# A change to a kernel

A Trainium2 kernel in raw Bass. Each change is traced through the code before it is run; then its result is given, and at the end why.

## The inputs

From the reference program:

~~~python
D_MODEL = 1024
BATCH = 1
SEQ = 1024
DEPTH = 1
DEC_BATCH = 1
DEC_SEQ = 256
PAST_LEN = 128
F32 = jnp.float32
HEAD_DIM = 64
MIX_WIDTH = D_MODEL
N_HEADS_A = MIX_WIDTH // (2 * HEAD_DIM)
WIDTH_A = N_HEADS_A * HEAD_DIM
N_HEADS_B = MIX_WIDTH // (2 * HEAD_DIM)
N_KV_B = N_HEADS_B // 4
WIDTH_B = N_HEADS_B * HEAD_DIM
KV_WIDTH_B = N_KV_B * HEAD_DIM
IN_COLS = 3 * WIDTH_A + WIDTH_B + 2 * KV_WIDTH_B
SPLITS = (WIDTH_A, 2 * WIDTH_A, 3 * WIDTH_A, 3 * WIDTH_A + WIDTH_B, 3 * WIDTH_A + WIDTH_B + KV_WIDTH_B)
DILATED_PATTERNS = ((128, 1), (512, 4), (2048, 16))
ROPE_THETA = 500000.0
ROPE_DIMS_A = HEAD_DIM // 4
AXIAL_THETA = 10000.0
GRID_W = 64
Q_BLOCK = 128
N_GROUPS = 4
EXPERTS_PER_GROUP = 8
N_EXPERTS = N_GROUPS * EXPERTS_PER_GROUP
TOP_K_IN_GROUP = 2
D_EXPERT = D_MODEL // 2
MOE_BLOCK = 128
EPS = 1e-6
NEG = -1e30
kernel_name = 'hybrid_dilated_axial_hmoe_encoder'
_drawn_inputs = setup_inputs
def setup_inputs(seed: int = 0) -> dict:
    key = jax.random.key(seed)
    ks = jax.random.split(key, 26)
    D = D_MODEL
    nrm = jax.random.normal
    return {
        'x_prompt': nrm(ks[0], (BATCH, SEQ, D), F32),
        'x_sample': nrm(ks[1], (DEC_BATCH, DEC_SEQ, D), F32),
        'c_prompt': nrm(ks[2], (BATCH, D), F32),
        'c_sample': nrm(ks[3], (DEC_BATCH, D), F32),
        'ln1_g': 1.0 + 0.05 * nrm(ks[4], (DEPTH, D), F32),
        'ln2_g': 1.0 + 0.05 * nrm(ks[5], (DEPTH, D), F32),
        'w_ada': 0.5 * D ** -0.5 * nrm(ks[6], (DEPTH, D, 6 * D), F32),
        'b_ada': 0.02 * nrm(ks[7], (DEPTH, 6 * D), F32),
        'w_in': D ** -0.5 * nrm(ks[8], (DEPTH, D, IN_COLS), F32),
        'w_out': MIX_WIDTH ** -0.5 * nrm(ks[9], (DEPTH, MIX_WIDTH, D), F32),
        'qn_g': 1.0 + 0.05 * nrm(ks[10], (DEPTH, HEAD_DIM), F32),
        'kn_g': 1.0 + 0.05 * nrm(ks[11], (DEPTH, HEAD_DIM), F32),
        'on_a_g': 1.0 + 0.05 * nrm(ks[12], (DEPTH, WIDTH_A), F32),
        'on_b_g': 1.0 + 0.05 * nrm(ks[13], (DEPTH, WIDTH_B), F32),
        'w_rg': D ** -0.5 * nrm(ks[14], (DEPTH, D, N_GROUPS), F32),
        'b_rg': 0.01 * nrm(ks[15], (DEPTH, N_GROUPS), F32),
        'w_re': D ** -0.5 * nrm(ks[16], (DEPTH, D, N_EXPERTS), F32),
        'b_re': 0.01 * nrm(ks[17], (DEPTH, N_EXPERTS), F32),
        'w1': D ** -0.5 * nrm(ks[18], (DEPTH, N_EXPERTS, D, D_EXPERT), F32),
        'w3': D ** -0.5 * nrm(ks[19], (DEPTH, N_EXPERTS, D, D_EXPERT), F32),
        'w2': D_EXPERT ** -0.5 * nrm(ks[20], (DEPTH, N_EXPERTS, D_EXPERT, D), F32),
        'lnf_g': 1.0 + 0.05 * nrm(ks[21], (D,), F32),
        'w_adaf': 0.5 * D ** -0.5 * nrm(ks[22], (D, 2 * D), F32),
        'b_adaf': 0.02 * nrm(ks[23], (2 * D,), F32),
    }
def setup_inputs(seed=0):
    import zlib
    import numpy as np
    out = dict(_drawn_inputs(seed))
    spreads = {}
    factors = {'ln1_g': 4.974,
     'ln2_g': 3.299,
     'qn_g': 8.0,
     'kn_g': 8.0,
     'on_a_g': 4.43,
     'on_b_g': 4.625,
     'b_rg': 37.895,
     'b_re': 8.0}
    for name, (base, spread) in spreads.items():
        noise = np.random.default_rng([zlib.crc32(name.encode()), seed]).standard_normal(out[name].shape)
        drawn = base * np.exp(spread * noise) if base else spread * noise
        out[name] = jnp.asarray(drawn.astype(out[name].dtype))
    for name, factor in factors.items():
        out[name] = (out[name] * factor).astype(out[name].dtype)
    return out
~~~

## The kernel

This version passes the check below. Parts that the changes do not touch are left out, as marked.

~~~python
from contextlib import ExitStack
import numpy as np
import concourse.bass as bass
from concourse import mybir
F32 = mybir.dt.float32
F32R = mybir.dt.float32r
BF16 = mybir.dt.bfloat16
I32 = mybir.dt.int32
ALU = mybir.AluOpType
ACT = mybir.ActivationFunctionType
AX = mybir.AxisListType
P = 128
D = 1024
KC = D // P
# ... lines 15 to 18 left out
HD = 64
NHA = NHB = 8
# ... lines 21 to 24 left out
EPS = 1e-6
NG, EPG, NE, FE = 4, 8, 32, 512
# ... lines 27 to 31 left out
WIN = 256
NOV = (2 * T) // P - 1
NBLK = NE + NOV
NRAW, NEXTRA = 12, 8
BLOCKS = [(0, 512), (512, 1024), (1024, 1536), (1536, 2048), (2048, 2304)]
class Steps:
    def __init__(self, eng, sem):
        self.eng, self.sem, self.base, self.n = eng, sem, 0, 0
    def did(self, ins):
        ins.then_inc(self.sem, 1)
        self.n += 1
    def wait(self):
        self.eng.wait_ge(self.sem, self.base + self.n)
# ... lines 45 to 50 left out
class Memory:
# ... lines 52 to 63 left out
    def sb(self, name, shape, dt=F32):
        return self.ctx.enter_context(self.nc.sbuf_tensor(f"{self.prefix}_{name}", shape, dt))
    def ps(self, name, shape=(P, 512), dt=F32):
        return self.ctx.enter_context(self.nc.psum_tensor(f"{self.prefix}_{name}", list(shape), dt))
    def sem(self, name):
        self.owned.append(self.nc.alloc_semaphore(f"{self.prefix}_{name}"))
        return self.owned[-1]
    def sems(self, name, n):
        return [self.sem(f"{name}{i}") for i in range(n)]
def make_identity(nc, eng, ident, sem):
    eng.memset(ident[:], 0.0).then_inc(sem, 1)
    eng.wait_ge(sem, 1)
    eng.affine_select(out=ident[:], in_=ident[:], compare_op=ALU.not_equal, fill=1.0, base=0,
                      pattern=[[-1, P]], channel_multiplier=1).then_inc(sem, 1)
def stage_modulation(nc, retired, w_hi, w_lo, cT, first, x_all, c_all, w_ada, b_ada, ln1_g, w_in, rope_tab, qn_g, kn_g, mods):
# ... lines 79 to 86 stand in the diff
        c_sb, norm_w, row = first.sh1[0:2, :], first.a1[0:2, :], first.x[0:2]
        ident = m.sb("ident", [2, 2])
# ... lines 89 to 97 stand in the diff
            k, half = divmod(n, 2)
            cols = slice(half * WHALF, (half + 1) * WHALF)
            eng.wait_ge(hi_ready, n + 1)
            eng.tensor_tensor(w_lo[:, k, cols], ring[:, (NC + n) % NR, :], w_hi[:, k, cols].bitcast(F32), ALU.subtract).then_inc(made, 1)
        block = m.block()
        @block.sync
        def _(sp):
            sp.dma_start(c_sb[:], c_all).then_inc(c_loaded, 16)
            for n in range(NC + NWC):
# ... lines 107 to 116 stand in the diff
                             ).then_inc(ring_loaded[n % NR], 16)
            sp.wait_ge(row_stored, 32)
            first.load_tiles(sp, x_all, rope_tab, qn_g, kn_g)
            first.load_mods(sp, mods, 0)
        @block.gpsimd
        def _(pool):
            for v in range(NV):
                pool.dma_start(row[:, v, :], b_ada[v * D:(v + 1) * D].unsqueeze(0).to_broadcast([2, D])).then_inc(bias_loaded[v], 16)
            pool.dma_start(norm_w[:], ln1_g[:].unsqueeze(0).to_broadcast([2, D])).then_inc(norm_w_loaded, 16)
            pool.memset(ident[:], 0.0).then_inc(id_made, 1)
            pool.wait_ge(id_made, 1)
            pool.affine_select(out=ident[:], in_=ident[:], compare_op=ALU.not_equal, fill=1.0, base=0,
# ... lines 129 to 139 stand in the diff
            act.activation(c_sb[:], c_sb[:], ACT.Silu).then_inc(silued, 1)
            for n in range(NWC):
                k, half = divmod(n, 2)
# ... lines 143 to 155 stand in the diff
                    dve.wait_ge(bias_loaded[v], 16)
                    dve.tensor_tensor(row[:, v, :], row[:, v, :], pm[v][:], ALU.add).then_inc(row_ready, 1)
                if n == ROW_AT:
                    dve.wait_ge(row_ready, 2)
                    dve.wait_ge(norm_w_loaded, 16)
# ... lines 161 to 166 stand in the diff
            pe.wait_ge(id_made, 2)
            for k in range(KC):
                mm = pe.transpose(pc[:, 2 * k:2 * k + 2], c_sb[:, k:D:KC], ident[:])
            mm.then_inc(cT_ready, 1)
            pe.wait_ge(cT_copied, 1)
            for n in range(NC):
                v, k = divmod(n, KC)
                pe.wait_ge(ring_loaded[n % NR], 16 * (n // NR + 1))
                for j in range(D // HALF):
                    mm = pe.matmul(pm[v][:, j * HALF:(j + 1) * HALF], cT[:, 2 * k:2 * k + 2], ring[:, n % NR, j * HALF:(j + 1) * HALF],
                                   start=(k == 0), stop=(k == KC - 1))
                mm.then_inc(ring_used, 1)
class First:
    def __init__(self, m):
        self.x, self.rope = m.sb("x", [P, 2, D]), m.sb("rope", [P, 2, 160])
# ... lines 182 to 187 stand in the diff
            sp.dma_start(self.rope[:, t, :], rope_tab[t * P:(t + 1) * P, :]).then_inc(self.rope_loaded[t], 16)
        sp.dma_start(self.gqk[:, 0, :], qn_g[:].unsqueeze(0).to_broadcast([P, HD])).then_inc(self.mods_loaded, 16)
        sp.dma_start(self.gqk[:, 1, :], kn_g[:].unsqueeze(0).to_broadcast([P, HD])).then_inc(self.mods_loaded, 16)
    def load_mods(self, sp, mods, s):
        sp.dma_start(self.sh1[:], mods[s, 0, :].unsqueeze(0).to_broadcast([P, D])).then_inc(self.mods_loaded, 16)
        sp.dma_start(self.a1[:], mods[s, 1, :].unsqueeze(0).to_broadcast([P, D])).then_inc(self.mods_loaded, 16)
def stage_projection(nc, retired, w_hi, w_lo, cT, first, x_all, mods, rope_tab, w_ada, b_ada, w_adaf, b_adaf, ln2_g, lnf_g, q_dram, k_dram, v_dram):
    CW, KS, NR = 256, 4, 2
    with ExitStack() as ctx:
        m = Memory(nc, ctx, "prj", retired)
        x, rope, a1, sh1, gqk = first.x, first.rope, first.a1, first.sh1, first.gqk
        x_loaded, rope_loaded, mods_loaded = first.x_loaded, first.rope_loaded, first.mods_loaded
# ... lines 200 to 204 left out
        ident = m.sb("ident", [P, P])
        ss, ms, rstd = m.sb("ss", [P, 2]), m.sb("ms", [P, 2]), m.sb("rstd", [P, 2])
        ss8, ms8, rs8 = m.sb("ss8", [P, 8]), m.sb("ms8", [P, 8]), m.sb("rs8", [P, 8])
        neghalf, eps = m.sb("neghalf", [P, 8]), m.sb("eps", [P, 8])
        tp = m.ps("tp", (P, D))
        pp = [m.ps(f"pp{n}") for n in range(4)]
        names = ("const_made", "ss_ready", "ms_ready", "rstd_ready", "h_mul", "h_ready", "tp_ready",
                 "hi_ready", "hT_ready", "reduced", "ms8_ready", "rs8_ready", "dve_own")
        (const_made, ss_ready, ms_ready, rstd_ready, h_mul, h_ready, tp_ready, hi_ready, hT_ready, reduced,
         ms8_ready, rs8_ready, dve_own) = (m.sem(n) for n in names)
# ... lines 215 to 218 left out
        PLACE = (slice(0, 512), slice(512, 1024), None, slice(1024, 1536), slice(1536, 1792))
        vectors = [(w_ada, b_ada, v * D, {4: ln2_g}.get(v)) for v in range(2, 6)] + [(w_adaf, b_adaf, 0, None), (w_adaf, b_adaf, D, lnf_g)]
        PARTS = [(v, part) for v in range(len(vectors)) for part in range(D // CW)]
        SCALED = [i for i, (v, _) in enumerate(PARTS) if vectors[v][3] is not None]
        NSLOT = len(PARTS) * KC // KS
        ring = m.sb("ring", [P, NR, KS, CW])
        row, norm_w = m.sb("row", [2, 2, CW]), m.sb("norm_w", [2, CW])
        pm = [m.ps(f"pm{i}", (P, HALF)) for i in range(2)]
        PLACES = [(t, n) for t in range(NT) for n in ((3, 4, 0, 1, 2) if t == LAST else (0, 1, 2, 3, 4))]
        PLACE_OF = {place: g for g, place in enumerate(PLACES)}
        ring_loaded, bias_loaded = m.sems("ring_loaded", NR), m.sems("bias_loaded", 2)
        ring_used, scaled, norm_w_loaded, row_stored = (
            m.sem(n) for n in ("ring_used", "scaled", "norm_w_loaded", "row_stored"))
        moved = m.sb("moved", [2, CW])
        group_added, group_moved = m.sem("group_added"), m.sem("group_moved")
# ... lines 234 to 241 left out
        def _(sp):
            def load_x(t, b):
                sp.dma_start(x[:, b, :], x_all[bass.ts(t, P), :]).then_inc(x_loaded[b], 16)
            def load_rope(t, b):
                sp.dma_start(rope[:, b, :], rope_tab[bass.ts(t, P), :]).then_inc(rope_loaded[b], 16)
            def load_ring(i):
# ... lines 248 to 250 left out
                if i >= NR:
                    sp.wait_ge(ring_used, i - NR + 1)
                sp.dma_start(ring[:, i % NR], w.rearrange("(p k) n -> p k n", k=KC)[:, c * KS:(c + 1) * KS, c0 + col * CW:c0 + (col + 1) * CW]
                             ).then_inc(ring_loaded[i % NR], 16)
            def load_bias(i):
# ... lines 256 to 258 left out
                if i >= 2:
                    sp.wait_ge(row_stored, 16 * (i - 1))
                sp.dma_start(row[:, i % 2, :], b[cols].unsqueeze(0).to_broadcast([2, CW])).then_inc(bias_loaded[i % 2], 16)
                if i in SCALED:
                    if SCALED.index(i):
                        sp.wait_ge(scaled, SCALED.index(i))
                    sp.dma_start(norm_w[:], norm[part * CW:(part + 1) * CW].unsqueeze(0).to_broadcast([2, CW])).then_inc(norm_w_loaded, 16)
            def store_row(i):
                v, part = PARTS[i]
                if i in SCALED:
                    sp.wait_ge(scaled, SCALED.index(i) + 1)
                else:
                    sp.wait_ge(group_added, KS * (i + 1))
                sp.dma_start(mods[:, 2 + v, part * CW:(part + 1) * CW], row[:, i % 2, :]).then_inc(row_stored, 16)
            for i in range(NR):
                load_ring(i)
            load_bias(0)
            load_bias(1)
# ... lines 277 to 283 stand in the diff
                    first.load_mods(sp, mods, 1)
                for n in order(last):
                    slot = PLACE_OF[t, n]
                    if slot % 2 and slot + 2 < NSLOT:
                        load_ring(slot + 1)
                        load_ring(slot + 2)
                    if slot >= 2 and slot % 2 == 0 and slot <= NSLOT:
                        store_row(slot // 2 - 1)
# ... lines 292 to 303 left out
                    rows = values[:].rearrange("p h d -> p (h d)") if n == 2 else stage[:, PLACE[n]]
                    sp.dma_start(dst[bass.ts(t, P), c:c + w], rows).then_inc(stored[n], 16)
                if not peeled or t + 2 < NT:
# ... lines 307 to 311 left out
            sp.wait_ge(row_stored, 16 * len(PARTS))
        @block.gpsimd
        def _(pool):
            pool.memset(neghalf[:], -0.5)
            pool.memset(eps[:], EPS)
            pool.memset(values[:], 1.0)
            make_identity(nc, pool, ident, const_made)
            def rstd_of(t, b):
                pool.wait_ge(ss_ready, t + 1)
# ... lines 321 to 327 stand in the diff
                for j in range(2):
                    w = (8, NKVB)[j]
                    pool.wait_ge(reduced, 2 * t + j + 1)
                    pool.tensor_tensor(ms8[:, 0:w], ss8[:, 0:w], eps[:, 0:w], ALU.add).then_inc(ms8_ready, 1)
                    pool.wait_ge(ms8_ready, 2 * t + j + 1)
                    pool.tensor_tensor(rs8[:, 0:w], ms8[:, 0:w], neghalf[:, 0:w], ALU.pow).then_inc(rs8_ready, 1)
            tiles(pool, body)
        @block.scalar
        def _(act):
            def square(t, b, u):
                act.wait_ge(x_loaded[b], (u + 1) * 16)
                if not isinstance(t, int) or t:
                    act.wait_ge(tp_ready, t)
                act.activation(h[:], x[:, b, :], ACT.Square, scale=D ** -0.5, accum_out=ss[:, b:b + 1]).then_inc(ss_ready, 1)
            def split_hi(t, b):
# ... lines 343 to 349 stand in the diff
                    square(t + 1, 1 - b, u + b)
                for n in order(last):
                    lo, hi = BLOCKS[n]
                    act.wait_ge(proj_ready[n], t + 1)
                    act.wait_ge(stored[n], (t + 1) * (16 if n < 4 else 32))
                    if n == 2:
                        act.copy(values[:, :, 0:HD], pp[PLACE_OF[t, n] % 4][:].rearrange("p (h d) -> p h d", d=HD)).then_inc(copied[n], 1)
                    else:
                        act.copy(stage[:, PLACE[n]], pp[PLACE_OF[t, n] % 4][:, 0:hi - lo]).then_inc(copied[n], 1)
                    if n >= 3:
                        w = (512, 128)[n - 3]
                        act.wait_ge(staged[7 - n], t + 1)
                        act.activation(sq[:, 0:w], pp[PLACE_OF[t, n] % 4][:, 0:w], ACT.Square, scale=HD ** -0.5).then_inc(squared[n], 1)
                    if n == 2 and not last:
                        split_hi(t + 1, 1 - b)
            for n in range(5):
                act.sem_inc(stored[n], 16 if n < 4 else 32)
            act.sem_inc(staged[4], 1)
            tiles(act, body)
        @block.vector
        def _(dve):
            own = Steps(dve, dve_own)
            def make_h(t, b, u, s):
                dve.wait_ge(rstd_ready, t + 1)
                dve.wait_ge(mods_loaded, 64 + 32 * s)
                dve.scalar_tensor_tensor(out=h[:], in0=x[:, b, :], scalar=rstd[:, b:b + 1], in1=a1[:], op0=ALU.mult,
                                         op1=ALU.mult).then_inc(h_mul, 1)
                dve.wait_ge(h_mul, t + 1)
                dve.tensor_tensor(h[:], h[:], sh1[:], ALU.add).then_inc(h_ready, 1)
            def split_lo(t, b):
                dve.wait_ge(hi_ready, t + 1)
                dve.tensor_tensor(hT_lo[:, b].rearrange("p k t -> p (k t)"), tp[:],
                                  hT_hi[:, b].rearrange("p k t -> p (k t)").bitcast(F32), ALU.subtract).then_inc(hT_ready, 1)
            def rope_a(t, b, u, n, last):
# ... lines 384 to 390 left out
                dve.tensor_tensor(a, v[:, :, 0:16], cos, ALU.mult)
                dve.tensor_tensor(c[:, :, 0:8], v[:, :, 8:16], sin[:, :, 0:8], ALU.mult)
                own.did(dve.tensor_tensor(c[:, :, 8:16], v[:, :, 0:8], sin[:, :, 8:16], ALU.mult))
                own.wait()
                dve.tensor_tensor(v[:, :, 0:16], a, c, ALU.add).then_inc(staged[n], 1)
            def norm_b(t, b, u, n, last):
# ... lines 397 to 402 left out
                dve.tensor_reduce(ss8[:, 0:H], sq[:, 0:W].rearrange("p (h d) -> p h d", d=HD), AX.X, ALU.add).then_inc(reduced, 1)
                dve.wait_ge(rs8_ready, 2 * t + j + 1)
                dve.wait_ge(staged[3 if j else 4 if last else 1], t + 1)
                own.did(dve.tensor_tensor(v3, v3, rs8[:, 0:H].unsqueeze(2).to_broadcast([P, H, HD]), ALU.mult))
                own.wait()
                own.did(dve.tensor_tensor(v3, v3, gqk[:, j, :].unsqueeze(1).to_broadcast([P, H, HD]), ALU.mult))
# ... lines 409 to 413 left out
                dve.tensor_tensor(t1[:, 0:W].rearrange("p (h d) -> p h d", d=HD), v3, cos, ALU.mult)
                for c in range(2):
                    step = dve.tensor_tensor(s5[:, :, :, c, :], v5[:, :, :, 1 - c, :],
                                             sin[:, :, c, :].unsqueeze(1).to_broadcast([P, H, 2, 16]), ALU.mult)
                own.did(step)
                own.wait()
                dve.tensor_tensor(v, t1[:, 0:W], sq[:, 0:W], ALU.add).then_inc(staged[n], 1)
            def take_row(i):
                dve.wait_ge(ring_used, (i + 1) * KC // KS)
                dve.wait_ge(bias_loaded[i % 2], 16 * (i // 2 + 1))
                r = row[:, i % 2, :]
                dve.tensor_tensor(r, r, pm[i % 2][0:2, 0:CW], ALU.add).then_inc(group_added, 1)
                for j in range(1, KS):
                    dve.wait_ge(group_added, KS * i + j)
                    dve.tensor_copy(moved[:], pm[i % 2][32 * j:32 * j + 2, 0:CW]).then_inc(group_moved, 1)
                    dve.wait_ge(group_moved, (KS - 1) * i + j)
                    dve.tensor_tensor(r, r, moved[:], ALU.add).then_inc(group_added, 1)
                if i in SCALED:
# ... lines 432 to 438 stand in the diff
                    make_h(t + 1, 1 - b, u + b, s_next)
                for n in order(last):
                    slot = PLACE_OF[t, n]
                    if slot and slot % 2 == 0 and slot <= NSLOT:
                        take_row(slot // 2 - 1)
                    if n != 2:
                        (norm_b if n >= 3 else rope_a)(t, b, u, n, last)
                    elif not last:
                        split_lo(t + 1, 1 - b)
            tiles(dve, body)
        @block.tensor
        def _(pe):
            def transposes(t):
                pe.wait_ge(h_ready, t + 1)
# ... lines 453 to 459 stand in the diff
                    return
                part, c = divmod(i, KC // KS)
                pe.wait_ge(ring_loaded[i % NR], 16 * (i // NR + 1))
                if part >= 2 and c == 0:
                    pe.wait_ge(group_added, KS * (part - 1))
                for k in range(KS):
                    j = 2 * (c * KS + k)
                    mm = pe.matmul(pm[part % 2][32 * k:32 * k + 32, 0:CW], cT[:, j:j + 32], ring[:, i % NR, k, :], start=(c == 0), stop=(c == 1))
# ... lines 468 to 470 left out
            for n in range(5):
                pe.sem_inc(bank_read[n], 1)
# ... lines 473 to 491 left out
class Ahead:
    def __init__(self, m):
        self.raw, self.ident = m.sb("raw", [P, NRAW, D]), m.sb("ident", [P, P])
        self.gain = m.sb("gain", [P, KC])
        self.raw_loaded, self.w_loaded = m.sems("raw_loaded", NRAW), m.sems("w_loaded", KC)
        self.o_loaded, self.x_loaded, self.gain_loaded = m.sems("o_loaded", 2), m.sems("x_loaded", 2), m.sem("gain_loaded")
    def load_weights(self, sp, w_out, on_a_g, on_b_g, x_all):
# ... lines 499 to 503 left out
        for t in range(2):
            sp.dma_start(self.raw[:, KC + 2 + t, :], x_all[t * P:(t + 1) * P, :]).then_inc(self.x_loaded[t], 16)
# ... lines 506 to 508 left out
def stage_dilated(nc, retired, ahead, kT_b, kL_b, v2_b, parts_b, qT_b, ident_f, ident, fold, q_dram, k_dram, v_dram, count_tab, branches, y_dram):
# ... lines 510 to 516 left out
    with ExitStack() as ctx:
# ... lines 518 to 532 left out
        tp = [m.ps(f"tp{i}") for i in range(2)]
        op = [m.ps(f"op{i}") for i in range(2)]
        gp = [m.ps(f"gp{i}") for i in range(2)]
        names = ("id_made", "id_ready", "zeros_made", "pads_made", "zeros_stored", "counts_loaded", "v_loaded", "kv_loaded",
                 "qb_loaded", "k_hi", "q_hi", "k_lo", "q_lo", "b_hi", "b_lo", "turned", "turn_kept", "scores_ready", "masked",
                 "exped", "tp_ready", "pT_kept", "pv_ready", "o_kept")
        (id_made, id_ready, zeros_made, pads_made, zeros_stored, counts_loaded, v_loaded, kv_loaded, qb_loaded, k_hi, q_hi,
         k_lo, q_lo, b_hi, b_lo, turned, turn_kept, scores_ready, masked, exped, tp_ready, pT_kept, pv_ready, o_kept
         ) = (m.sem(n) for n in names)
# ... lines 542 to 556 left out
        def _(sp):
# ... lines 558 to 578 left out
            for h in range(NHA):
# ... lines 580 to 596 left out
                if 1 <= h < NHA - 1:
                    if h == 1:
                        sp.wait_ge(zeros_made, 1)
                    first, end = NE + (h - 1) * NOV // (NHA - 2), NE + h * NOV // (NHA - 2)
                    sp.dma_start(y_dram[first * P:end * P, :].rearrange("(p b) (r d) -> p (b r) d", p=P, d=WIN),
                                 zeros[:].unsqueeze(1).to_broadcast([P, (end - first) * D // WIN, WIN])).then_inc(zeros_stored, 16)
# ... lines 603 to 633 left out
        def _(act):
# ... lines 635 to 685 left out
            def exp(n):
                h, i = divmod(n, STEPS)
                act.wait_ge(masked, n + 1)
                if n >= 2:
                    act.wait_ge(tp_ready, n - 1)
                for x in range(2):
                    step = act.activation(prob[:, n % 2, x, :], s[:, n % 2, x, :], ACT.Exp, bias=ob[:, h % 2, i, x, HD + 1:BW], scale=-1.0)
# ... lines 693 to 701 left out
            for n in range(LAST):
# ... lines 703 to 713 left out
                if i == 4:
                    if h + 2 < NHA:
                        split_hi(h + 2)
                    elif h + 2 == NHA:
                        split_hi_b(0)
        @block.vector
        def _(dve):
            dve.wait_ge(id_made, 2)
            dve.tensor_copy(ident[:], ident_f[:]).then_inc(id_ready, 1)
            dve.tensor_tensor(fold[:], ident_f[:, 0:HD], ident_f[:, HD:P], ALU.add).then_inc(id_ready, 1)
# ... lines 724 to 727 left out
            def mask(n):
# ... lines 729 to 736 left out
                for x in range(2):
                    if i == NT0:
                        table = 5 + x
                    elif x == 0:
# ... lines 741 to 743 left out
                    step = dve.tensor_tensor_reduce(s[:, n % 2, x, :], sc[n % 2][:, x * WIN:(x + 1) * WIN], counts[:, table, :], -SCALE, 3e38,
                                                    ALU.add, ALU.min, ob[:, h % 2, i, x, HD + 1:BW])
                step.then_inc(masked, 1)
            def keep_pT(n):
                dve.wait_ge(tp_ready, n + 1)
                if n >= 2:
                    dve.wait_ge(pv_ready, n - 1)
                dve.tensor_copy(pT[:, n % 2].rearrange("p c t -> p (c t)"), tp[n % 2][:]).then_inc(pT_kept, 1)
# ... lines 752 to 766 left out
        def _(pe):
            def turn(h, i):
# ... lines 769 to 773 left out
                for t in range(w):
                    if what == 2:
                        src = parts_q[:, h % 2, t0 + t].rearrange("p a d -> p (a d)")
                    elif what == 0:
# ... lines 778 to 780 left out
                    mm = pe.transpose(gp[n % 2][:, t * P:(t + 1) * P].bitcast(F32R), src, ident[:])
                mm.then_inc(turned, 1)
            def turn_b(i):
# ... lines 784 to 787 left out
                for j in range(4):
# ... lines 789 to 791 left out
                    elif what == "k":
# ... lines 793 to 795 left out
                    mm = pe.transpose(gp[n % 2][:, j * P:(j + 1) * P].bitcast(F32R), src, ident[:])
                mm.then_inc(turned, 1)
            def scores(n):
# ... lines 799 to 804 left out
                for x in range(2):
                    near_keys = slice(SAMPLE, SAMPLE + WIN) if i == NT0 else slice(i * P, i * P + WIN)
                    hi, lo = kT[:, b, near_keys], kL[:, b, near_keys]
                    if i == NT0:
                        rows = slice(S0 + x * P, S0 + (x + 1) * P)
                    elif x == 0:
                        rows = slice(i * P, (i + 1) * P)
                    else:
                        g, c = divmod(i, 4)
                        rows = slice(g * 512 + c, (g + 1) * 512, 4)
                        hi, lo = far_k[:, b, c, :], far_l[:, b, c, :]
                    out = sc[n % 2][:, x * WIN:(x + 1) * WIN]
                    pe.matmul(out, qT[:, b, rows], hi, start=True, stop=False)
                    mm = pe.matmul(out, qT[:, b, rows], lo, start=False, stop=True)
                mm.then_inc(scores_ready, 1)
            def p_transposes(n):
# ... lines 821 to 823 left out
                for j in range(4):
                    mm = pe.transpose(tp[n % 2][:, j * P:(j + 1) * P], prob[:, n % 2, j // 2, (j % 2) * P:(j % 2 + 1) * P], ident_f[:])
                mm.then_inc(tp_ready, 1)
            def values(n):
# ... lines 828 to 834 left out
                for x in range(2):
                    c = (2 * (n % 3) + x) * VW
                    for j in range(2):
                        if i == NT0:
                            v = v_sam[:, j, h, :]
                        elif x == 0:
# ... lines 841 to 865 left out
def stage_grouped(nc, retired, ahead, w_out, on_a_g, on_b_g, x_all, kT, kL, v2, parts0, qT0, ident_f, ident, fold, q_dram, branches, o_dram):
    near_dram, far_dram = branches
    G = NHB // NKVB
    TILES = (0, 1, 2, NT0, 3, 4, NT0 + 1, 5, 6, 7)
    MAIN = [tile < NT0 for tile in TILES]
    UNITS = [(t, kv) for t in range(NT) for kv in range(NKVB)]
    STEPS = [(u, hh) for u, (t, _) in enumerate(UNITS) for hh in (range(G) if MAIN[t] else (None,))]
# ... lines 873 to 881 left out
    with ExitStack() as ctx:
# ... lines 883 to 893 left out
        zero, neghalf = m.sb("zero", [P, 1]), m.sb("neghalf", [P, 1])
        osq, mso, rso = m.sb("osq", [P, WA]), m.sb("mso", [P, 2]), m.sb("rso", [P, 2])
        sc = [m.ps(f"sc{i}", (P, S0)) for i in range(2)]
        tp = [m.ps(f"tp{i}") for i in range(2)]
# ... lines 898 to 900 left out
        (consts, mso_ready, rso_ready, normed, q_hi, q_lo, used, qT_kept, scores_ready, masked, exped, pv_ready, oT_kept, rden_ready,
         o_ready, gapped, weighted, summed, rsum_ready, merged, lowest) = (m.sem(n) for n in names)
        tp_ready, hi_kept, lo_kept = m.sems("tp_ready", 2), m.sems("hi_kept", 2), m.sems("lo_kept", 2)
# ... lines 904 to 921 left out
        def _(sp):
            def load_q(t):
                sp.dma_start(q[:, t % 2, :], q_dram[TILES[t] * P:(TILES[t] + 1) * P, WA:2 * WA]).then_inc(q_loaded[t % 2], 16)
            def load_branches(t):
                rows = slice(TILES[t] * P, (TILES[t] + 1) * P)
                sp.dma_start(near[:, t % 2], near_dram[rows]).then_inc(parts_loaded[t % 2], 16)
                if MAIN[t]:
                    sp.dma_start(far[:, t % 2], far_dram[rows]).then_inc(parts_loaded[t % 2], 16)
# ... lines 930 to 954 left out
        def _(pool):
            pool.memset(zero[:], 0.0).then_inc(consts, 1)
            pool.memset(neghalf[:], -0.5).then_inc(consts, 1)
# ... lines 958 to 965 left out
            def join(t):
# ... lines 967 to 972 left out
                pool.tensor_tensor(near[:, b, :, 0:VW], near[:, b, :, 0:VW], far[:, b, :, 0:VW], ALU.add).then_inc(summed, 1)
            def divide(t):
# ... lines 975 to 978 left out
                pool.tensor_tensor(o[:, b, 0, :].rearrange("p (h d) -> p h d", d=HD), near[:, b, :, 0:HD],
                                   rsum[:].unsqueeze(2).to_broadcast([P, NHA, HD]), ALU.mult).then_inc(merged, 1)
            def norm_o(t, g):
                n = 2 * t + g + 1
                pool.wait_ge(mso_ready, n)
                pool.tensor_tensor(rso[:, g:g + 1], mso[:, g:g + 1], neghalf[:], ALU.pow).then_inc(rso_ready, 1)
                pool.wait_ge(rso_ready, n)
                pool.tensor_scalar(o[:, t % 2, g, :], o[:, t % 2, g, :], rso[:, g:g + 1], None, ALU.mult).then_inc(normed, 1)
# ... lines 987 to 1000 left out
        def _(act):
            def exp(n):
                u, hh = STEPS[n]
                act.wait_ge(masked, n + 1)
                if n >= 2:
                    act.wait_ge(tp_ready[1], n - 1)
                if hh is not None:
                    act.activation(prob[:, n % 2, :], s[:, n % 2, :], ACT.Exp, bias=neg_max[:, u % 2, hh:hh + 1], scale=-1.0,
                                   accum_out=den[:, u % 4, hh:hh + 1]).then_inc(exped, 1)
                    return
                for j in range(G):
                    c = slice(j * S1, (j + 1) * S1)
                    step = act.activation(prob[:, n % 2, c], s[:, n % 2, c], ACT.Exp, bias=neg_max[:, u % 2, j:j + 1], scale=-1.0,
                                          accum_out=den[:, u % 4, j:j + 1])
                step.then_inc(exped, 1)
            def keep_hi(n):
                u, hh = STEPS[n]
                for half in range(2):
                    act.wait_ge(tp_ready[half], n + 1)
# ... lines 1020 to 1051 left out
        def _(dve):
# ... lines 1053 to 1076 left out
            def take_o(u):
# ... lines 1078 to 1082 left out
                dve.tensor_tensor(o[:, t % 2, 1, kv * G * HD:(kv + 1) * G * HD].rearrange("p (h d) -> p h d", d=HD),
                                  gp[:, 0:G * HD].rearrange("p (h d) -> p h d", d=HD),
                                  rden[:, u % 2, :].unsqueeze(2).to_broadcast([P, G, HD]), ALU.mult).then_inc(o_ready, 1)
# ... lines 1086 to 1143 left out
        def _(pe):
# ... lines 1145 to 1162 left out
            def p_transposes(n):
                pe.wait_ge(exped, n + 1)
                c = NT0 // 2
                for half in range(2):
# ... lines 1167 to 1170 left out
                    mm.then_inc(tp_ready[half], 1)
# ... lines 1172 to 1224 left out
def stage_output(nc, retired, ahead, w1, w3, logits, o_dram, x_all, mods, w_rg, b_rg, w_re, b_re,
                 x1, h2_dram):
    NL = NG + NE
    with ExitStack() as ctx:
        m = Memory(nc, ctx, "out", retired)
        w_hi, w_lo = m.sb("w_hi", [P, KC, D], F32R), m.sb("w_lo", [P, KC, D], F32R)
        ring, ring_loaded, gain, ident = ahead.raw, ahead.raw_loaded, ahead.gain, ahead.ident
        raw_loaded, o_loaded, x_loaded, gain_loaded = ahead.w_loaded, ahead.o_loaded, ahead.x_loaded, ahead.gain_loaded
# ... lines 1233 to 1238 left out
        ss, ms, rstd = m.sb("ss", [P, 1]), m.sb("ms", [P, 1]), m.sb("rstd", [P, 1])
        neghalf, eps = m.sb("neghalf", [P, 1]), m.sb("eps", [P, 1])
        tp, tp2 = m.ps("tp", (P, D)), m.ps("tp2", (P, D))
# ... lines 1242 to 1246 left out
        (consts, w_consts, hi_ready, lo_ready, mods_loaded, tp_ready, oT_hi_ready, oT_ready, gated, x1_ready, ss_ready,
         ms_ready, rstd_ready, h2_mul, h2_ready, tp2_ready, h2T_ready, logits_ready, logits_kept, carried,
         h2_stored
         ) = (m.sem(n) for n in names)
# ... lines 1251 to 1263 left out
        def _(sp):
            def load(t, b):
                sp.dma_start(o[:, b, :], o_dram[bass.ts(t, P), :]).then_inc(o_loaded[b], 16)
                sp.dma_start(x[:, b, :], x_all[bass.ts(t, P), :]).then_inc(x_loaded[b], 16)
            def load_mods(s):
                for dst, v in ((g1, 2), (sh2, 3), (a2, 4)):
                    sp.dma_start(dst[:], mods[s, v, :].unsqueeze(0).to_broadcast([P, D])).then_inc(mods_loaded, 16)
# ... lines 1271 to 1275 left out
            def body(t, b, u, s):
                if not isinstance(t, int) or t + 2 < NT:
                    sp.wait_ge(x1_ready, t + 1)
                    sp.sem_inc(carried, 1)
# ... lines 1280 to 1285 left out
            sp.wait_ge(lo_ready, 2 * KC)
            sp.wait_ge(tp_ready, NT)
# ... lines 1288 to 1294 left out
        def _(pool):
            pool.memset(neghalf[:], -0.5).then_inc(consts, 1)
            pool.memset(eps[:], EPS).then_inc(consts, 1)
            pool.wait_ge(consts, 2)
            def body(t, b, u, s):
                pool.wait_ge(ss_ready, t + 1)
                pool.tensor_tensor(ms[:], ss[:], eps[:], ALU.add).then_inc(ms_ready, 1)
                pool.wait_ge(ms_ready, t + 1)
                pool.tensor_tensor(rstd[:], ms[:], neghalf[:], ALU.pow).then_inc(rstd_ready, 1)
            tiles(pool, body)
        @block.scalar
        def _(act):
            act.wait_ge(gain_loaded, 32)
            act.sem_inc(h2_stored, 16)
            def weights_hi(i):
# ... lines 1310 to 1312 left out
                act.activation(w_hi[:, k, cols], wraw[:, k, cols], ACT.Copy, scale=gain[:, k:k + 1]).then_inc(hi_ready, 1)
            def split_hi(t, b):
                act.wait_ge(tp_ready, t + 1)
# ... lines 1316 to 1429 left out
def stage_route(nc, retired, extra, extra_loaded, xg, x_loaded, h2_dram, w2, w3, logits, gates, slots, tokens, overflow):
# ... lines 1431 to 1433 left out
    with ExitStack() as ctx:
# ... lines 1435 to 1443 left out
        rows = m.sb("rows", [P, 2], I32)
# ... lines 1445 to 1455 left out
        before = m.sb("before", [P, NT + 1, NE], BF16)
# ... lines 1457 to 1463 left out
        tp = m.ps("tp")
# ... lines 1465 to 1492 left out
        def _(sp):
            for n in range(NEXTRA):
                w, k = (w2[0], FE // P) if n < NEXTRA // 2 else (w3[1], KC)
                rows = slice(n, n + 1) if n < NEXTRA // 2 else slice(2 * n - NEXTRA, 2 * n - NEXTRA + 2)
# ... lines 1497 to 1603 left out
def stage_experts(nc, retired, xg, x_loaded, ident, raw, raw_loaded, extra, extra_loaded, tokens, overflow, h2_dram, w1, w3, w2, y_dram):
    FC = FE // P
    CH, NSPL = D, 6
    with ExitStack() as ctx:
        m = Memory(nc, ctx, "exp", retired)
        w_hi, w_lo = m.sb("w_hi", [P, NSPL, CH], F32R), m.sb("w_lo", [P, NSPL, CH], F32R)
        rows = m.sb("rows", [P, 2], I32)
# ... lines 1611 to 1615 left out
        py, txp = m.ps("py", (P, D)), m.ps("txp", (P, D))
# ... lines 1617 to 1647 left out
        def first(e):
# ... lines 1649 to 1917 left out
def stage_combine(nc, retired, raw, ident, gates, slots, x1, y_dram, mods, out):
    NY, NM, AHEAD = 3, 3, 4
    with ExitStack() as ctx:
# ... lines 1921 to 1924 left out
        ms, rstd, neghalf = m.sb("ms", [P, 2]), m.sb("rstd", [P, 2]), m.sb("neghalf", [P, 1])
# ... lines 1926 to 1928 left out
        (eps_made, half_made, gate_ready, mixed, gated, x2_ready, ms_ready, rstd_ready, scaled, res_ready) = (m.sem(n) for n in names)
# ... lines 1930 to 2025 left out
def hybrid_encoder_kernel(nc, x_all, c_all, ln1_g, ln2_g, w_ada, b_ada, w_in, w_out, qn_g, kn_g, on_a_g, on_b_g,
# ... lines 2027 to 2029 left out
    mods = scratch("mods", (2, 8, D))
# ... lines 2031 to 2035 left out
    with ExitStack() as ctx:
        m = Memory(nc, ctx, "in", retired)
        w_hi, w_lo = m.sb("w_hi", [P, KC, IN_COLS], F32R), m.sb("w_lo", [P, KC, IN_COLS], F32R)
        cT, first = m.sb("cT", [P, 2 * KC + 32]), First(m)
# ... lines 2040 to 2044 left out
    with ExitStack() as ctx:
# ... lines 2046 to 2048 left out
        ident_f, ident, fold = ahead.ident, m.sb("ident", [P, P], F32R), m.sb("fold", [P, HD])
        stage_dilated(nc, retired, ahead, kT, kL, v2, partsB, qTB, ident_f, ident, fold, q, k, v, count_tab, branches, y)
        stage_grouped(nc, retired, ahead, w_out, on_a_g, on_b_g, x_all, kT, kL, v2, partsB, qTB, ident_f, ident, fold, q, branches, o)
    with ExitStack() as ctx:
# ... lines 2053 to 2057 left out
        with ExitStack() as ring_ctx:
# ... lines 2059 to 2063 left out
            xg, x_loaded = beside.sb("xg", [P, 2, D]), beside.sems("x_loaded", 2)
# ... lines 2065 to 2076 left out
    for S in (S0, S1):
# ... lines 2078 to 2083 left out
def count_table():
# ... lines 2085 to 2087 left out
    key, row = np.arange(WIN)[None, :], np.arange(P)[:, None]
# ... lines 2089 to 2116 left out
~~~

## The check

Each version is built for the chip and then run in the instruction-level simulator with its race detector on. The run must end, and the outputs must be finite and agree with the reference within bounds. A version can fail by a data race, a semaphore race, a deadlock, NaN or inf, wrong values, a read of memory that it has not written, or a refusal by the build. The simulator fills memory that was never written with NaN and refuses most reads of bytes that still belong to an earlier tile.

## Change 1, to the kernel above

~~~diff
--- before.py
+++ after.py
@@ -79,8 +79,7 @@
     NR = 10
     WHALF = IN_COLS // 2
     NV, NC, NWC = 2, 2 * KC, 2 * KC
-    ON_POOL, ROW_AT = (1, 4, 7, 10), 6
-    ON_DVE = [n for n in range(NWC) if n not in ON_POOL]
+    ROW_AT, SQUARE_AT = 6, 13
     with ExitStack() as ctx:
         m = Memory(nc, ctx, "mod", retired)
         ring = m.sb("ring", [P, NR, WHALF])
@@ -89,9 +88,9 @@
         pc = m.ps("pc")
         pm = [m.ps(f"pm{i}", [2, D]) for i in range(2)]
         names = ("c_loaded", "silued", "id_made", "cT_ready", "cT_copied", "ring_used", "hi_ready", "lo_ready", "row_ready",
-                 "scaled", "norm_w_loaded", "row_stored", "pad_made", "pool_lo")
+                 "scaled", "norm_w_loaded", "row_stored", "pad_made", "ss_made", "ms_made", "rstd_made", "h_mul", "small_made")
         (c_loaded, silued, id_made, cT_ready, cT_copied, ring_used, hi_ready, lo_ready, row_ready,
-         scaled, norm_w_loaded, row_stored, pad_made, pool_lo) = (m.sem(n) for n in names)
+         scaled, norm_w_loaded, row_stored, pad_made, ss_made, ms_made, rstd_made, h_mul, small_made) = (m.sem(n) for n in names)
         ring_loaded = m.sems("ring_loaded", NR)
         bias_loaded = m.sems("bias_loaded", 2)
         def split_low(eng, n, made):
@@ -107,10 +106,8 @@
                 if n >= NR:
                     if n - NR < NC:
                         sp.wait_ge(ring_used, n - NR + 1)
-                    elif n - NR - NC in ON_POOL:
-                        sp.wait_ge(pool_lo, ON_POOL.index(n - NR - NC) + 1)
                     else:
-                        sp.wait_ge(lo_ready, ON_DVE.index(n - NR - NC) + 1)
+                        sp.wait_ge(lo_ready, n - NR - NC + 1)
                 k, v = (n % KC, n // KC) if n < NC else divmod(n - NC, 2)
                 w, width = (w_ada, D) if n < NC else (w_in, WHALF)
                 sp.dma_start(ring[:, n % NR, 0:width], w.rearrange("(p k) n -> p k n", k=KC)[:, k, v * width:(v + 1) * width]
@@ -129,11 +126,15 @@
                                pattern=[[-1, 2]], channel_multiplier=1).then_inc(id_made, 1)
             pool.wait_ge(row_ready, 1)
             pool.dma_start(mods[:, 0, :], row[:, 0, :]).then_inc(row_stored, 16)
-            for i, n in enumerate(ON_POOL):
-                if i == 2:
-                    pool.wait_ge(scaled, 1)
-                    pool.dma_start(mods[:, 1, :], row[:, 1, :]).then_inc(row_stored, 16)
-                split_low(pool, n, pool_lo)
+            pool.memset(first.eps[:], EPS).then_inc(small_made, 1)
+            pool.memset(first.neghalf[:], -0.5).then_inc(small_made, 1)
+            pool.wait_ge(scaled, 1)
+            pool.dma_start(mods[:, 1, :], row[:, 1, :]).then_inc(row_stored, 16)
+            pool.wait_ge(small_made, 2)
+            pool.wait_ge(ss_made, 1)
+            pool.tensor_tensor(first.ms[:], first.ss[:], first.eps[:], ALU.add).then_inc(ms_made, 1)
+            pool.wait_ge(ms_made, 1)
+            pool.tensor_tensor(first.rstd[:], first.ms[:], first.neghalf[:], ALU.pow).then_inc(rstd_made, 1)
         @block.scalar
         def _(act):
             act.wait_ge(c_loaded, 16)
@@ -143,13 +144,18 @@
                 i = NC + n
                 act.wait_ge(ring_loaded[i % NR], 16 * (i // NR + 1))
                 act.copy(w_hi[:, k, half * WHALF:(half + 1) * WHALF], ring[:, i % NR, :]).then_inc(hi_ready, 1)
+                if n == SQUARE_AT:
+                    act.wait_ge(first.x_loaded[0], 16)
+                    act.wait_ge(lo_ready, NWC - NR + 1)
+                    act.activation(ring[:, (NC + NWC - NR) % NR, 0:D], first.x[:, 0, :], ACT.Square, scale=D ** -0.5, accum_out=first.ss[:]
+                                   ).then_inc(ss_made, 1)
         @block.vector
         def _(dve):
             dve.memset(cT[:], 0.0).then_inc(pad_made, 1)
             dve.wait_ge(pad_made, 1)
             dve.wait_ge(cT_ready, 1)
             dve.tensor_copy(cT[:, 0:2 * KC], pc[:, 0:2 * KC]).then_inc(cT_copied, 1)
-            for n in ON_DVE:
+            for n in range(NWC):
                 if n in (0, ROW_AT):
                     v = n // ROW_AT
                     dve.wait_ge(ring_used, (v + 1) * KC)
@@ -161,6 +167,12 @@
                     dve.scalar_tensor_tensor(out=row[:, 1, :], in0=row[:, 1, :], scalar=1.0, in1=norm_w[:], op0=ALU.add, op1=ALU.mult
                                              ).then_inc(scaled, 1)
                 split_low(dve, n, lo_ready)
+            x0 = first.x[:, 0, :]
+            dve.wait_ge(rstd_made, 1)
+            dve.wait_ge(first.mods_loaded, 64)
+            dve.scalar_tensor_tensor(out=x0, in0=x0, scalar=first.rstd[:], in1=first.a1[:], op0=ALU.mult, op1=ALU.mult).then_inc(h_mul, 1)
+            dve.wait_ge(h_mul, 1)
+            dve.tensor_tensor(x0, x0, first.sh1[:], ALU.add)
         @block.tensor
         def _(pe):
             pe.wait_ge(silued, 1)
@@ -182,6 +194,8 @@
         self.a1, self.sh1, self.gqk = m.sb("a1", [P, D]), m.sb("sh1", [P, D]), m.sb("gqk", [P, 2, HD])
         self.x_loaded, self.rope_loaded = m.sems("x_loaded", 2), m.sems("rope_loaded", 2)
         self.mods_loaded = m.sem("mods_loaded")
+        small = m.sb("small", [P, 8])
+        self.ss, self.ms, self.rstd, self.eps, self.neghalf = (small[:, i:i + 1] for i in range(5))
     def load_tiles(self, sp, x_all, rope_tab, qn_g, kn_g):
         for t in range(2):
             sp.dma_start(self.x[:, t, :], x_all[t * P:(t + 1) * P, :]).then_inc(self.x_loaded[t], 16)
@@ -277,7 +291,10 @@
             def body(t, b, u, s_next, last):
                 peeled = isinstance(t, int)
                 if not peeled or t + 2 < NT:
-                    sp.wait_ge(h_ready, t + 1)
+                    if peeled and t == 0:
+                        sp.wait_ge(tp_ready, 1)
+                    else:
+                        sp.wait_ge(h_ready, t + 1)
                     load_x(t + 2, b)
                 if peeled and t == NT0 - 2:
                     sp.wait_ge(h_ready, NT0)
@@ -321,7 +338,8 @@
                 pool.tensor_tensor(ms[:, b:b + 1], ss[:, b:b + 1], eps[:, 0:1], ALU.add).then_inc(ms_ready, 1)
                 pool.wait_ge(ms_ready, t + 1)
                 pool.tensor_tensor(rstd[:, b:b + 1], ms[:, b:b + 1], neghalf[:, 0:1], ALU.pow).then_inc(rstd_ready, 1)
-            rstd_of(0, 0)
+            pool.sem_inc(ms_ready, 1)
+            pool.sem_inc(rstd_ready, 1)
             def body(t, b, u, s_next, last):
                 if not last:
                     rstd_of(t + 1, 1 - b)
@@ -343,7 +361,7 @@
                 act.wait_ge(tp_ready, t + 1)
                 act.copy(hT_hi[:, b].rearrange("p k t -> p (k t)")[:, 0:HALF], tp[:, 0:HALF])
                 act.copy(hT_hi[:, b].rearrange("p k t -> p (k t)")[:, HALF:D], tp[:, HALF:D]).then_inc(hi_ready, 1)
-            square(0, 0, 0)
+            act.sem_inc(ss_ready, 1)
             split_hi(0, 0)
             def body(t, b, u, s_next, last):
                 if not last:
@@ -432,7 +450,8 @@
                     dve.wait_ge(group_added, KS * (i + 1))
                     dve.wait_ge(norm_w_loaded, 16 * (SCALED.index(i) + 1))
                     dve.scalar_tensor_tensor(out=r, in0=r, scalar=1.0, in1=norm_w[:], op0=ALU.add, op1=ALU.mult).then_inc(scaled, 1)
-            make_h(0, 0, 0, 0)
+            dve.sem_inc(h_mul, 1)
+            dve.sem_inc(h_ready, 1)
             split_lo(0, 0)
             def body(t, b, u, s_next, last):
                 if not last:
@@ -453,7 +472,8 @@
                 if not isinstance(t, int) or t:
                     pe.wait_ge(hT_ready, t)
                 for k in range(KC):
-                    mm = pe.transpose(tp[:, k * P:(k + 1) * P], h[:, k:D:KC], ident[:])
+                    rows = h[:, k:D:KC] if t else x[:, 0, k:D:KC]
+                    mm = pe.transpose(tp[:, k * P:(k + 1) * P], rows, ident[:])
                 mm.then_inc(tp_ready, 1)
             def modulate(i):
                 if i >= NSLOT:
~~~

### Trace

1. The diff, hunk by hunk.
- Constants: `ON_POOL` and `ON_DVE` go; `SQUARE_AT = 13` comes.
- Semaphores: `pool_lo` goes; `ss_made`, `ms_made`, `rstd_made`, `h_mul`, `small_made` come.
- SP ring loads from n = 26 on wait on `lo_ready` alone.
- Pool: four splits are replaced by two memsets, the second row store, an add and a pow on `first.small` columns.
- ACT: after n = 13, a Square of `first.x[:, 0]` into a ring slot with `accum_out=first.ss`.
- DVE: all 16 splits, then scale and shift of `first.x[:, 0]` in place.
- `First`: `small` [P, 8].
- Projection: SP waits `tp_ready` 1 for t = 0. Tile 0's work on Pool, ACT and DVE becomes `sem_inc`. PE's tile 0 transposes read `x[:, 0]`.

2. Ring reuse. NR = 10, NC = NWC = 16, so n runs 0 to 31. The first load that waits on `lo_ready` is n = 26, value 26-10-16+1 = 1; the last is n = 31, value 6. DVE increments `lo_ready` once per n in order, so value m means splits 0 to m-1 are done. Each split waits `hi_ready` n+1, so ACT's copy of that slot is done too. All removed `pool_lo` waits went with their increments.

3. Can the ACT square deadlock? It needs `x_loaded[0]` 16. SP issues that after all ring loads (`lo_ready` 6) and `row_stored` 32. The second store needs `scaled`, made by DVE at n = 6, which needs `hi_ready` values and `ring_used` 16. ACT has copied up to n = 13 by then, so nothing waits on ACT beyond 13 first. Pool issues the second store before `pool.wait_ge(ss_made, 1)`, so no cycle forms there. DVE reaches `rstd_made` only after its loop; splits 14 and 15 need ACT copies that follow the square, and the square does not need those splits.

4. Does the Square output hit live data? The slot is (16+16-10) % 10 = 2. Loads into slot 2 are n = 2, 12, 22; the next would be 32, which does not exist. Load 22 is w_in index 6, last read by split 6, giving `lo_ready` 7. The wait is NWC-NR+1 = 7, exactly right. WHALF is 2304/2 = 1152, so 0:D fits the slot.

5. Aliases. `row` lies in `first.x[0:2]`, `norm_w` in `a1`, `c_sb` in `sh1`. The x, a1 and sh1 loads follow `sp.wait_ge(row_stored, 32)`. Both row stores have landed; the second follows `scaled`, which read `norm_w`. `c_sb` was read by PE before `cT_ready`, which precedes the matmuls and so the rows. These uses are closed.

6. Small columns. Pool writes `eps` and `neghalf` and waits `small_made` 2, which also serves the rule that consecutive Pool instructions are no barrier. `ss` comes from ACT with `ss_made`, `ms` is waited through `ms_made`, and `rstd` is passed by `rstd_made`. Add and pow on [P, 1] SBUF operands are the forms used by the passing code.

7. DVE tail. It waits `rstd_made` 1, which implies the x load and the Square's read of x have completed. `mods_loaded` 64 is the full sum of four DMAs (two `gqk`, `sh1`, `a1`), so no partial count passes. The first op is waited via `h_mul` 1, then `dve.tensor_tensor(x0, x0, first.sh1[:], ALU.add)` carries no increment.
Is that last write ordered before PE's read in the next stage? `dve.sem_inc(h_ready, 1)` is a sequencer operation and alone proves no completion. The order must come from the end of `m.block()`, whose body is left out. The printed code already crosses stages there: the last splits raise `lo_ready` to 16, yet no printed line waits above 6 in that stage, and `w_lo` is used afterwards. Whether the boundary waits for an unsignalled instruction rests on that block's drain, so a small uncertainty remains.

8. Is t an int for tile 0 in the projection? SP and DVE both index `PLACE_OF[t, n]`, a dict keyed by Python ints, so every projection body is unrolled. Thus `if t else x[:, 0, k:D:KC]` picks x for tile 0 only, and `peeled and t == 0` is taken. The slice is 128 fp32 columns with step 8, the same shape as `h[:, k:D:KC]`.

9. Overwriting x[:, 0]. `load_x(2, 0)` now waits `tp_ready` 1, raised by the last of tile 0's eight transposes; matmuls complete in order. No other reader of tile 0 remains. For t = 1, `h_ready` 2 comes from `make_h(1)`, after the square of x[:, 1]. SP has issued ring slots 0 and 1 and both biases first, so tile 0's transposes need nothing behind this wait.

10. Counts after substitution. `ss_ready`, `ms_ready`, `rstd_ready`, `h_mul` and `h_ready` each get one increment from their usual engine.
- Tile 1: square waits `x_loaded[1]` 16 and `tp_ready` 1, making `ss_ready` 2. Pool waits 2, makes `ms_ready` 2 and `rstd_ready` 2. DVE waits 2, makes `h_mul` 2 and `h_ready` 2.
- Tile 2: `x_loaded[0]` 32 and `tp_ready` 2, values of 3 in the rest.
- Last tile: the values are NT, as before. Each `sem_inc` precedes later increments on the same queue, so no other increment can stand in for it.

11. Waits lost with the removed block. DVE's `mods_loaded` 64 recurs in `make_h(1)` before any `norm_b` reads `gqk`, and was met in the modulation stage. Projection's `ident` and `values` on Pool were once also covered by the `rstd_ready` chain. Now PE needs its own `const_made` wait. `make_identity` signals `const_made`, and the affected PE lines 468 to 470 are left out, so a wait there cannot be checked. With such a wait, ACT's writes to `values` follow through `tp_ready`, since the values memset precedes the identity memset on Pool.

12. Space during modulation, bytes per partition: weights 147456, cT 192, x 8192, rope 1280, a1 and sh1 8192, gqk 512, small 32, ring 46080, ident 8: 211944. The limit by the Trainium skill's SBUF page is about 208 KiB, leaving about 900. The projection total has left-out buffers and cannot be formed; growth is 32 bytes.

13. Values. Tile 0 gets x·rstd·a1 + sh1 with the same scale D^-0.5, eps and power, so the numbers are unchanged.

14. Weighing. No printed line shows a fault. The riskiest new access is PE's read of `x[:, 0]` in place of `h`: its overwrite is closed by `sp.wait_ge(tp_ready, 1)`, and its producer by the stage boundary. Residual risk is that boundary, the unseen `const_made` wait and the tight projection space. The forecast is a pass.

Verdict before the run: it passes the check (chance of passing: 80 in 100).

### Result

The version passed the check.

## Why change 1 passed

A near version failed with a data race:

~~~text
RaceCondition: Single-core race (core 0)
READ(in_small) without proper synchronization with prior op WRITE(in_small) which is Pool instruction #12, but this READ is only synchronized with Pool instructions through #10.
Prior Instruction I-128 :  PL Memset out=[dt.float32@in_small_set+3:[[8, 128], [1, 1]]] mode=Const constant=897988541 
Current Instruction I-133 :  PL TensorTensor wait:S[mod_ss_made]>=1 out=[dt.float32@in_small_set+1:[[8, 128], [1, 1]]] in=[dt.float32@in_small_set:[[8, 128], [1, 1]], dt.float32@in_small_set+3:[[8, 128], [1, 1]]] op=AluOpType.add  update:S[mod_ms_made]++1
~~~

From that version to this one:

~~~diff
--- before.py
+++ after.py
@@ -89,7 +89,7 @@
         pm = [m.ps(f"pm{i}", [2, D]) for i in range(2)]
         names = ("c_loaded", "silued", "id_made", "cT_ready", "cT_copied", "ring_used", "hi_ready", "lo_ready", "row_ready",
-                 "scaled", "norm_w_loaded", "row_stored", "pad_made", "ss_made", "ms_made", "rstd_made", "h_mul")
+                 "scaled", "norm_w_loaded", "row_stored", "pad_made", "ss_made", "ms_made", "rstd_made", "h_mul", "small_made")
         (c_loaded, silued, id_made, cT_ready, cT_copied, ring_used, hi_ready, lo_ready, row_ready,
-         scaled, norm_w_loaded, row_stored, pad_made, ss_made, ms_made, rstd_made, h_mul) = (m.sem(n) for n in names)
+         scaled, norm_w_loaded, row_stored, pad_made, ss_made, ms_made, rstd_made, h_mul, small_made) = (m.sem(n) for n in names)
         ring_loaded = m.sems("ring_loaded", NR)
         bias_loaded = m.sems("bias_loaded", 2)
@@ -127,8 +127,9 @@
             pool.wait_ge(row_ready, 1)
             pool.dma_start(mods[:, 0, :], row[:, 0, :]).then_inc(row_stored, 16)
-            pool.memset(first.eps[:], EPS)
-            pool.memset(first.neghalf[:], -0.5)
+            pool.memset(first.eps[:], EPS).then_inc(small_made, 1)
+            pool.memset(first.neghalf[:], -0.5).then_inc(small_made, 1)
             pool.wait_ge(scaled, 1)
             pool.dma_start(mods[:, 1, :], row[:, 1, :]).then_inc(row_stored, 16)
+            pool.wait_ge(small_made, 2)
             pool.wait_ge(ss_made, 1)
             pool.tensor_tensor(first.ms[:], first.ss[:], first.eps[:], ALU.add).then_inc(ms_made, 1)
~~~

The easiest place to break was Pool reading constants that Pool itself had just written. `pool.memset(first.eps[:], EPS)` fills column 3 of `small`, and `first.ms[:], first.ss[:], first.eps[:]` reads it. In the near version the waits between them are on `scaled` and `ss_made`, which DVE and ACT raise; neither reports the memset's completion. The message names the pair: I-128 writes `in_small_set+3`, and I-133, waiting only on `mod_ss_made`, reads it while ordered through Pool instruction #10, not #12.

The deciding rule behind the message: a Pool read after Pool's own write needs a completion wait or an explicit drain. Both memsets now increment `small_made`, and `pool.wait_ge(small_made, 2)` precedes the add. The value 2 also covers `neghalf` for the pow. `ms` keeps its own `ms_made` wait.

The Trainium skill's GPSIMD page describes stale reads across different Q7 cores. Here both operands cover the same 128 partitions, so that page alone would not condemn the near version. In the projection, `make_identity` waits on `const_made` after the constant memsets, which orders that stage's `eps`.

Two other risks close in the printed code. Square overwrites slot 2 only after `lo_ready` 7, and `load_x(2, 0)` waits for `tp_ready` 1.

The trace in hindsight. The forecast was right. Step 6 decided it: it counted `small_made` 2 before the add. Steps 4 and 9 closed the slot and tile reuse.

Step 7 is false in "no printed line waits above 6 in that stage": `act.wait_ge(lo_ready, NWC - NR + 1)` waits for 7, as step 4 had found.

Step 7's stage boundary and step 11's `const_made` wait rested on left-out lines; step 12 left the projection total unformed. The pass settles all three for the build and the simulator, not for the chip.

To carry over. When a change adds constants written and then read by Pool itself, check for a completion wait that covers the writing memsets, or an explicit drain; a wait on another engine's semaphore that does not report the memsets' completion does not order the pair for the checker.
